# A change to a kernel

A Trainium2 kernel in raw Bass. Each change is traced through the code before it is run; then its result is given, and at the end why.

## The inputs

From the reference program:

~~~python
D_MODEL = 1024
BATCH = 1
SEQ = 1024
DEPTH = 2
DEC_BATCH = 8
DEC_SEQ = 16
PAST_LEN = 256
CHUNK = 64
QBLOCK = 128
N_GROUPS = 4
GROUP_W = D_MODEL // N_GROUPS
MIX_W = N_GROUPS * GROUP_W
EPS = 1e-6
MLA_H = 4
MLA_DN = 64
MLA_DR = 32
MLA_DV = GROUP_W // MLA_H
MLA_R = 128
ROPE_THETA = 10000.0
DIFF_H = 4
DIFF_DH = GROUP_W // (2 * DIFF_H)
SGU_H = 4
SGU_CHUNK = 128
SGU_DC = GROUP_W // SGU_H
GDN_H = 4
GDN_DK = GROUP_W // GDN_H
GDN_DV = GROUP_W // GDN_H
GDN_CONV = 4
GDN_CHUNK = 64
D_FF = 2816
FFN_CONV = 3
T5_BUCKETS = 32
T5_MAX_DIST = 128
IN_COLS = (MLA_H * (MLA_DN + MLA_DR), MLA_R, MLA_DR,
           2 * DIFF_H * DIFF_DH, 2 * DIFF_H * DIFF_DH, 2 * DIFF_H * DIFF_DH,
           GROUP_W, GROUP_W,
           3 * GROUP_W, GROUP_W, GDN_H, GDN_H)
D_IN = sum(IN_COLS)
kernel_name = 'hybrid_streaming_encoder_step'
~~~

The reference program's inputs, by name, type and shape:

~~~text
x_prompt: float32 [1, 1024, 1024]
x_sample: float32 [8, 16, 1024]
cache_mla_latent: float32 [2, 8, 256, 128]
cache_mla_krope: float32 [2, 8, 256, 32]
cache_diff_k: float32 [2, 8, 256, 4, 2, 32]
cache_diff_v: float32 [2, 8, 256, 4, 64]
state_gdn_conv: float32 [2, 8, 3, 768]
state_gdn_s: float32 [2, 8, 4, 64, 64]
state_ffn_conv: float32 [2, 8, 2, 5632]
t5_table: float32 [32, 4]
final_g: float32 [1024]
norm1_g: float32 [2, 1024]
w_in: float32 [2, 1024, 2856]
mla_lat_g: float32 [2, 128]
mla_w_uk: float32 [2, 128, 4, 64]
mla_w_uv: float32 [2, 128, 4, 64]
diff_lam_q1: float32 [2, 32]
diff_lam_k1: float32 [2, 32]
diff_lam_q2: float32 [2, 32]
diff_lam_k2: float32 [2, 32]
diff_sub_g: float32 [2, 64]
sgu_ln_g: float32 [2, 256]
sgu_ln_b: float32 [2, 256]
sgu_w: float32 [2, 4, 128, 128]
sgu_b: float32 [2, 4, 128]
gdn_conv_w: float32 [2, 4, 768]
gdn_a_log: float32 [2, 4]
gdn_dt_bias: float32 [2, 4]
gdn_norm_g: float32 [2, 64]
w_out: float32 [2, 1024, 1024]
norm2_g: float32 [2, 1024]
ffn_w_up: float32 [2, 1024, 5632]
ffn_conv_w: float32 [2, 3, 5632]
ffn_w_down: float32 [2, 2816, 1024]
~~~

## The kernel

This version passes the check below. Parts that the changes do not touch are left out, as marked.

~~~python
from contextlib import ExitStack, contextmanager
import concourse.bass as bass
from concourse import mybir
F32 = mybir.dt.float32
F32R = mybir.dt.float32r
ALU = mybir.AluOpType
ACT = mybir.ActivationFunctionType
AX_X = mybir.AxisListType.X
P = 128
DEPTH = 2
D_MODEL, SEQ, DEC_BATCH, DEC_SEQ, PAST = 1024, 1024, 8, 16, 256
SAMPLE = DEC_BATCH * DEC_SEQ
TOK = SEQ + SAMPLE
KD = D_MODEL // P
TT = TOK // P
PT_TILES = SEQ // P
NB, BLK = 3, TOK // 3
HEADS, HD = 4, 64
# ... lines 19 to 67 left out
    tiles, ups = [], 0
# ... lines 69 to 78 left out
def build(nc, d):
    top = ExitStack()
    with top:
# ... lines 82 to 85 left out
        def at(name, shape, byte, dtype=F32):
            used[name] = used.get(name, 0) + 1
            size = 4
            for n in shape[1:]:
                size *= n
            byte = int(byte)
            assert byte % 32 == 0 and byte + size <= 4 * slab, (name, byte, size)
            return nc.alloc_sbuf_tensor_at(name if used[name] == 1 else f"{name}_{used[name]}", shape, dtype,
                                           offset=base + byte)
        def R(rows, more=0):
            return 49152 + int(rows * ROW) // 32 * 32 + more
# ... lines 97 to 146 left out
        PS = top.enter_context(nc.psum_tensor("PS", [P, 8, 512], F32))
        keep_names = ("w_in0", "w_in1", "w_hi", "w_lo", "x_moved", "kept_out", "out_done", "y_moved", "split_kept0", "split_kept1", "states_out")
        lsem = [top.enter_context(nc.semaphore(n)) for n in keep_names]
        w_loaded, (w_hid, w_lod, x_moved, kept_out, out_done, y_moved, kept0, kept1, states_out) = lsem[0:2], lsem[2:]
        def C(name):
            return cst[:, CC[name][0]:CC[name][1]]
# ... lines 153 to 157 left out
        def K8(name, rows, a=0, b=None):
# ... lines 159 to 171 left out
        def stage(*names):
            with ExitStack() as st:
                sems = [st.enter_context(nc.semaphore(n)) for n in names]
# ... lines 175 to 252 left out
        def bank(n, b, r=P):
# ... lines 254 to 360 left out
        def mla_stage(l):
# ... lines 362 to 368 left out
            with stage("mla_aux", "prod_ready", "freed_a", "freed_v", "lat_sq_ready", "lat_sum", "lat_ready", "kr_ready",
# ... lines 370 to 419 left out
                def _(act):
# ... lines 421 to 432 left out
                    for n in (0, 1):
                        for b in range(NB):
                            act.wait_ge(ready, (QN + n) * NB + b + 1)
                            for e in range(2):
                                ins = act.mul(qT[0:64, 2 * n + e, b * BLK:(b + 1) * BLK],
# ... lines 438 to 446 left out
                def _(dve):
# ... lines 448 to 474 left out
                    for b in range(NB):
# ... lines 476 to 479 left out
                        for hh in range(HEADS):
                            ins = dve.tensor_tensor(qT[64:96, hh, b * BLK:(b + 1) * BLK],
# ... lines 482 to 502 left out
        def diff_stage(l, bias_p):
            halves = at("split_rows", [P, 2, 2, TOK], R(24), F32R)
# ... lines 505 to 508 left out
            with stage("prod_ready", "freed_a", "dv_ready", "dv_freed", "lam_link", "lam_exp", "lam_dot", "bias_in",
# ... lines 510 to 612 left out
                def _(dve):
# ... lines 614 to 646 left out
                    for n in range(DIFF_TILES):
# ... lines 648 to 650 left out
                        for b in range(NB):
# ... lines 652 to 655 left out
                            ins = dve.tensor_tensor(halves[:, n % 2, 1, cols], src[:, cols],
# ... lines 657 to 664 left out
        def expand_stage(kT, val, lat_s):
            with stage("wide_ready", "wide_freed", "turned") as (block, (wready, wfreed, tready)):
                @block.tensor
                def _(pe):
# ... lines 669 to 677 left out
                    pe.transpose(PS[:, 6, 0:P], latT[:, SM], C("ident")).then_inc(tready, 1)
# ... lines 679 to 706 left out
        def prompt_attention(block, sems, comps, q_of, k_of, v_of, Pb, PTb, stat, bias, o_out, minus_lam=None):
            s_ready, max_done, p_done, r_ready, p_scaled, w_ready, pt_ready, pt_done, av_done, o_done, lnk = sems
            units = [(i, hh) for i in range(PT_TILES) for hh in range(HEADS)]
            U = len(units)
            def S(v, c):
# ... lines 712 to 717 left out
            def _(pe):
# ... lines 719 to 737 left out
                def values(v):
                    i, hh = units[v]
                    pe.wait_ge(pt_done, v + 1)
                    if hh == 0 and i >= 2:
                        pe.wait_ge(o_done, i - 1)
# ... lines 743 to 755 left out
            def _(dve):
# ... lines 757 to 769 left out
                for v in range(U):
# ... lines 771 to 780 left out
                    if comps == 2:
                        dve.wait_ge(p_scaled, v + 1)
                        dve.scalar_tensor_tensor(out=Pb[:, v % 2, 0, 0:n], in0=Pb[:, v % 2, 1, 0:n],
                                                 scalar=stat[:, 2, v, 1:2], in1=Pb[:, v % 2, 0, 0:n],
                                                 op0=ALU.mult, op1=ALU.add).then_inc(w_ready, 1)
# ... lines 786 to 790 left out
            def _(act):
                def copy_turned(v):
# ... lines 793 to 796 left out
                    act.copy(PTb[:, v % 2, 0:P * (i + 1)], PTP[:, 0:P * (i + 1)]).then_inc(pt_done, 1)
                def copy_out(i):
                    act.wait_ge(av_done, HEADS * (i + 1))
                    act.copy(o_out[:, :, i * P:(i + 1) * P],
                             PS[:, 6 + i % 2, 0:256].rearrange("p (t q) -> p t q", t=2)).then_inc(o_done, 1)
                for v in range(U):
                    i, hh = units[v]
                    n = P * (i + 1)
                    for c in range(comps):
# ... lines 806 to 808 left out
                        act.activation(Pb[:, v % 2, c, 0:n], S(v, c)[:, 0:n], ACT.Exp, bias=stat[:, 0, v, c:c + 1],
# ... lines 810 to 818 left out
                copy_out(PT_TILES - 1)
        class GdnStart:
            SEMS = ("zeroed", "s0_in", "moved", "decay_ready")
            LAG = 3
            MASKS = ("ident", "tri64", "neg64", "tri16", "neg16")
# ... lines 824 to 838 stand in the diff
                sp.wait_ge(self.zeroed, 1)
                for r in range(2):
                    rows = slice(64 * r, 64 * r + 64)
                    sp.dma_start(self.Sb[rows, :, :, 64 * r:64 * r + 64], d["c_gs"][l, rows]).then_inc(self.s0_in, 16)
                sp.wait_ge(self.moved, 32)
                sp.wait_ge(self.s0_in, 32)
            def decays(self, pe):
                cols8 = PS[:, 3, 384:384 + 8 * TT].rearrange("p (t c) -> p t c", c=8)
                for lo, hi, tri, blk in ((0, PT_TILES, "tri64", "blk64"), (PT_TILES, TT, "tri16", "blk16")):
                    pe.matmul(cols8[:, lo:hi, 0:4], C(tri), gd[:, lo:hi, :], start=True, stop=True)
                    mm = pe.matmul(cols8[:, lo:hi, 4:8], C(blk), gd[:, lo:hi, :], start=True, stop=True)
                mm.then_inc(self.decay_ready, 1)
            def columns(self, dve, link):
                for e, name in enumerate(self.MASKS):
                    for c in range(2):
                        ch = slice(64 * c, 64 * c + 64)
                        dve.tensor_copy(self.near[ch, e, :], C(name)[ch, ch])
                dve.memset(self.vn[:, :], 0.0)
                dve.memset(self.S[:, :, :, :], 0.0)
# ... lines 858 to 860 left out
        def head_norm_stage(parts, div, eps, prepare=None, sums_of=None, load=None, start=None):
# ... lines 862 to 866 left out
            col = at("head_col", [P, TT, 8], R(28))
            eps_c = at("head_eps", [P, TT, 8], R(28, 288))
            with stage("sq_ready", "sum_ready", "back_ready", "norm_done", "head_link", "recip_done", "root_done",
# ... lines 870 to 897 left out
                def _(act):
# ... lines 899 to 907 left out
                    def root(b):
# ... lines 909 to 914 left out
                        act.copy(inv[0:rows, b, :], PS[0:rows, 3, 0:BLK]).then_inc(row_done, 1)
# ... lines 916 to 949 left out
                def _(dve):
# ... lines 951 to 969 left out
                    def apply(b):
                        for n, (src, scale, gate) in enumerate(parts):
                            u = b * tiles + n
                            dve.wait_ge(back_ready, u + 1)
                            ins = dve.scalar_tensor_tensor(out=part(src, b), in0=part(src, b), scalar=scale,
                                                           in1=PS[:, 4 + u % BACK, 0:BLK], op0=ALU.mult, op1=ALU.mult)
                            if gate is not None:
                                link(ins)
                                dve.wait_ge(silu_done, len(gates))
                                ins = dve.tensor_tensor(part(src, b), part(src, b), part(gate, b), ALU.mult)
                            ins.then_inc(norm_done, 1)
# ... lines 981 to 987 left out
        def diff_gdn_stage(l, bias):
            pad = GDN_TAPS - 1
            W, S0 = conv_rows(GDN_TAPS)
            L = W - pad
# ... lines 992 to 1008 left out
            def S(c):
# ... lines 1010 to 1028 left out
            with stage(*names) as (block, sems):
# ... lines 1030 to 1193 left out
                def _(dve):
                    def attention():
# ... lines 1196 to 1208 left out
                        for v in range(U):
# ... lines 1210 to 1215 left out
                            dve.scalar_tensor_tensor(out=Pb[:, v % 2, 0, 0:n], in0=Pb[:, v % 2, 1, 0:n],
                                                     scalar=stat[:, 2, v, 1:2], in1=Pb[:, v % 2, 0, 0:n],
                                                     op0=ALU.mult, op1=ALU.add).then_inc(w_ready, 1)
# ... lines 1219 to 1227 left out
                    def projection():
                        link = Link(dve, glnk)
                        for t in range(ITEMS):
                            n, j = divmod(t - 26, TILE_ITEMS)
                            if 0 <= n < 6 and j % 2 == 0 and j // 2 < GDN_TAPS:
# ... lines 1233 to 1241 left out
                                else:
                                    ins = dve.scalar_tensor_tensor(out=acc[:, 0:L], in0=r[:, j:j + L], scalar=w,
# ... lines 1244 to 1246 left out
                                    else:
                                        ins.then_inc(cdone, 1)
# ... lines 1249 to 1251 left out
                def _(act):
                    def attention():
# ... lines 1254 to 1260 left out
                        def copy_out(m):
                            pair, i = divmod(m, PT_TILES)
                            act.wait_ge(av_done, 2 * (m + 1))
                            act.copy(d_out[:, pair, i * P:(i + 1) * P], PS[:, 5, 0:P]).then_inc(o_done, 1)
# ... lines 1265 to 1283 left out
                    def projection():
                        for t in range(ITEMS):
# ... lines 1286 to 1289 left out
                            if j == 0 and 0 <= u < GDN_TILES * NB:
# ... lines 1291 to 1297 left out
                                if n >= 6:
                                    act.copy(r[:, b * BLK:(b + 1) * BLK], src).then_inc(fa, 1)
                                elif b < 2:
                                    act.copy(r[:, pad + b * BLK:pad + (b + 1) * BLK], src).then_inc(fa, 1)
                                else:
                                    rest = SEQ - 2 * BLK
                                    act.copy(r[:, pad + 2 * BLK:pad + SEQ], src[:, 0:rest])
                                    act.copy(sample_view(r, GDN_TAPS, pad, DEC_SEQ),
# ... lines 1306 to 1310 left out
        def gdn_mix_stage(l, begun):
            order = [0, 2, 1, 3]
            LAG = begun.LAG
            dc, vn, S, Sb, qd = begun.dc, begun.vn, begun.S, begun.Sb, begun.qd
            near = begun.near
            gb = at("g_wide", [P, HEADS, 64], R(22, 0))
            TF = at("T_last", [P, HEADS, 64], R(22, 1024))
            ec = at("exp_col", [P, TT, 8], R(22, 2336))
            LT = at("decay_gap", [P, HEADS, 64], R(22, 2624))
            LTn = at("decay_gap_strict", [P, HEADS, 64], R(22, 3648))
            Er = at("exp_row", [P, 2, P], R(22, 4672))
            kb = at("k_beta", [P, 256], R(22, 7168))
            kt = at("k_tail", [P, LAG, 256], R(22, 9792))
            kbT = at("k_betaT", [P, 2, P], R(22, 12864))
            N0 = at("N_first", [P, HEADS, 64], R(22, 13888))
# ... lines 1326 to 1332 stand in the diff
            ktm = at("k_tail_masked", [P, DEC_BATCH, 256], R(31.3, 8192))
            ws_rows = at("ws_rows", [P, 256], R(31.3, 16384))
            IDENT, TRI, NEG_ = 0, (3, 1), (4, 2)
# ... lines 1336 to 1347 stand in the diff
                halves = (slice(0, 64), slice(64, 128))
                def levels(k):
                    return 4 if k == 0 else 6
                def tile_of(k):
                    return PT_TILES if k == 0 else k - 1
                def levels_before(k, less):
                    return sum(levels(j) - less for j in range(k))
                def chunks_before(k):
                    return 0 if k == 0 else 2 * k - 1
                def states_before(k):
                    return 0 if k == 0 else ROUNDS + 2 * (k - 1)
                def flat(ap):
                    return ap.rearrange("p o i -> p (o i)")
                def powers(s):
                    return W[:, 1 + s % 2]
                def walk(prep, level, scan):
# ... lines 1364 to 1370 stand in the diff
                                level(k, s)
                            if k >= 1:
                                scan(k - 1, s)
                            if prep_step is not None and k + 1 < TT:
                                prep(k + 1, prep_step)
                @block.sync
                def _(sp):
                    sp.wait_ge(st_done, ROUNDS)
                    for r in range(2):
                        rows = slice(64 * r, 64 * r + 64)
                        sp.dma_start(d["o_gs_s"][l, rows], Sb[rows, :, :, 64 * r:64 * r + 64]).then_inc(states_out, 16)
# ... lines 1382 to 1391 stand in the diff
                    for k in range(TT):
                        pool.wait_ge(gap_exp, k + 1)
                        pool.tensor_tensor(LTn[:, :, :], LT[:, :, :], masked(NEG_[int(k >= 1)]),
                                           ALU.mult).then_inc(gap_masked, 1)
                        pool.wait_ge(gap_masked, 2 * k + 1)
                        pool.tensor_tensor(LT[:, :, :], LT[:, :, :], masked(TRI[int(k >= 1)]),
                                           ALU.mult).then_inc(gap_masked, 1)
                        if k == 1:
                            pool.wait_ge(kb_ready, 1)
                            for b in range(DEC_BATCH):
                                ins = pool.tensor_scalar(ktm[:, b, :], kt[:, 0, :], C("batch_of_row")[:, b:b + 1],
                                                         None, ALU.mult)
                            ins.then_inc(ktm_ready, 1)
                        pool.wait_ge(nt0_done, k + 1)
                        pool.wait_ge(power_done, levels_before(k, 0))
                        pool.tensor_tensor(powers(1)[:, :, 64:128], NT0[:, :, :], masked(IDENT),
                                           ALU.add).then_inc(t1_done, 1)
                @block.tensor
                def _(pe):
                    def prep(k, i):
                        t = tile_of(k)
                        cols = slice(t * P, (t + 1) * P)
                        if i == 0:
                            pe.wait_ge(g_wide_ready, k + 1)
                            if k >= 1:
                                pe.wait_ge(n0_done, k)
# ... lines 1418 to 1427 left out
                        elif i == 1:
                            if k >= 1:
                                pe.wait_ge(qk_done, k)
# ... lines 1431 to 1450 left out
                        else:
                            pe.wait_ge(nt0_done, k + 1)
                            pe.wait_ge(qk_done, k + 1)
# ... lines 1454 to 1458 left out
                    def level(k, s):
                        L = levels(k)
                        pe.wait_ge(power_done, levels_before(k, 0) + s)
                        if s == 0:
                            pe.wait_ge(nt0_done, k + 1)
                            pe.wait_ge(n0_done, k + 1)
                            if k >= 1:
                                pe.wait_ge(n_done, levels_before(k, 1))
                        else:
                            pe.wait_ge(n_done, levels_before(k, 1) + s)
                            pe.wait_ge(t1_done, k + 1)
                        lo = 0 if s <= L - 3 else 64
                        hi = 64 if s == 0 else P
                        for o in range(HEADS):
                            for ch in halves:
                                n = N0[ch, o, :] if s == 0 else N[ch, s % 2, o, :]
                                moved = NT0[ch, o, :] if s == 0 else powers(s)[ch, o, lo:hi]
                                mm = pe.matmul(PS[ch, 5, o * P + lo:o * P + hi], n, moved, start=True, stop=True)
                        mm.then_inc(power_ready, 1)
                        if s < L - 1:
                            for o in range(HEADS):
                                for ch in halves:
                                    n = N0[ch, o, :] if s == 0 else N[ch, s % 2, o, :]
                                    nt = NT0[ch, o, :] if s == 0 else powers(s)[ch, o, 0:64]
                                    mm = pe.matmul(PS[ch, 6, o * 64:(o + 1) * 64], nt, n, start=True, stop=True)
                            mm.then_inc(n_ready, 1)
                    def scan(k, i):
                        v = k % LAG
                        if i == 0:
# ... lines 1488 to 1532 stand in the diff
                                    mm = pe.matmul(PS[:, 0, n * P + 16 * b:n * P + 16 * b + 16], Sb[:, b, n, :],
                                                   wT[:, n, bc], start=True, stop=True)
                            mm.then_inc(ws_ready, 1)
# ... lines 1536 to 1555 stand in the diff
                                    for n in range(2):
                                        mm = pe.matmul(PS[:, half, (2 * (b % 2) + n) * P:(2 * (b % 2) + n + 1) * P],
# ... lines 1558 to 1569 stand in the diff
                def _(act):
                    act.activation(flat(ec), flat(dc), ACT.Exp).then_inc(ec_ready, 1)
                    def prep(k, i):
                        if i == 0:
                            act.wait_ge(dec_ready, k + 1)
                            if k >= 1:
                                act.wait_ge(qd_ready, k)
                            act.activation(flat(Er), PS[:, 3, 256:512], ACT.Exp).then_inc(er_done, 1)
                        elif i == 1:
                            act.wait_ge(gap_arg, k + 1)
                            act.activation(LT[:, :, :], LT[:, :, :], ACT.Exp).then_inc(gap_exp, 1)
                        elif i == 2:
                            act.wait_ge(kbT_ready, k + 1)
                            act.copy(flat(kbT), PS[:, 3, 0:256]).then_inc(kbT_done, 1)
                        elif i == 4:
                            act.wait_ge(n0_ready, k + 1)
                            act.copy(flat(N0), PS[:, 3, 0:256]).then_inc(n0_done, 1)
                    def level(k, s):
                        if s < levels(k) - 1:
                            act.wait_ge(n_ready, levels_before(k, 1) + s + 1)
                            act.copy(flat(N[:, (s + 1) % 2]), PS[:, 6, 0:256]).then_inc(n_done, 1)
                    def scan(k, i):
# ... lines 1592 to 1610 stand in the diff
                    link = Link(dve, lnk)
                    def wide(ap):
                        return ap.unsqueeze(2).to_broadcast([P, HEADS, HD])
                    def by_head(ap):
                        return ap.rearrange("p (m e) -> p m e", m=HEADS)
                    def by_side(ap):
                        return ap.rearrange("p (r n) i -> p r (n i)", r=2)
                    def widen(k):
# ... lines 1619 to 1623 left out
                        for o in range(HEADS):
                            hh = order[o]
                            ins = dve.tensor_copy(gb[:, o, :], gd[:, t, hh:hh + 1].to_broadcast([P, 64]))
                        ins.then_inc(g_wide_ready, 1)
                    widen(0)
                    def prep(k, i):
                        t, v = tile_of(k), k % LAG
                        vq = LAG if k == 0 else v
                        cols = slice(t * P, (t + 1) * P)
                        step = 64 if t < PT_TILES else 16
                        if i == 0:
                            dve.wait_ge(er_done, k + 1)
                            for o in range(HEADS):
                                hh = order[o]
                                ins = dve.tensor_scalar(LT[:, o, :], PS[:, 3, o * 64:(o + 1) * 64], dc[:, t, hh:hh + 1],
                                                        0.0, ALU.subtract, ALU.min)
                            ins.then_inc(gap_arg, 1)
                        elif i == 1:
# ... lines 1642 to 1644 left out
                            k_ps, v_ps = PS[:, 4, 0:256], PS[:, 4, 256:512]
                            link(dve.tensor_tensor(by_head(kb[:, :]), by_head(k_ps), wide(beta[:, t, :]), ALU.mult))
                            dve.tensor_tensor(by_head(kt[:, v, :]), by_head(k_ps), wide(ec[:, t, 4:8]), ALU.mult)
                            dve.tensor_tensor(by_head(sol[:, v, 0, :]), by_head(v_ps), wide(beta[:, t, :]), ALU.mult)
# ... lines 1649 to 1675 stand in the diff
                        dve.wait_ge(power_ready, levels_before(k, 0) + s + 1)
                        got = PS[:, 5, :].rearrange("p (o i) -> p o i", o=HEADS)
                        if s == 0:
                            ins = dve.tensor_copy(powers(1)[:, :, 0:64], got[:, :, 0:64])
                        elif s <= L - 3:
                            b = s % 2
                            kept = W[:, 0:b + 2:b + 1, :, 64:128].rearrange("p z o i -> p o z i")
                            ins = dve.tensor_tensor(powers(s + 1).rearrange("p o (z i) -> p o z i", z=2),
                                                    got.rearrange("p o (z i) -> p o z i", z=2), kept, ALU.add)
                        else:
                            out = TF[:, :, :] if s == L - 1 else powers(s + 1)[:, :, 64:128]
                            ins = dve.tensor_tensor(out, got[:, :, 64:128], powers(s)[:, :, 64:128], ALU.add)
                        ins.then_inc(power_done, 1)
                    def add_round(r):
                        dve.wait_ge(st_ready, r + 1)
                        ps = PS[:, r % 2, :].rearrange("p (b n e) -> p b n e", b=2, n=2)
                        for h in range(2):
                            rows = slice(64 * h, 64 * h + 64)
                            for n in range(2):
                                sb = Sb[rows, 2 * r:2 * r + 2, n, rows]
                                ins = dve.tensor_tensor(sb, sb, ps[rows, :, n, rows], ALU.add)
# ... lines 1697 to 1720 stand in the diff
                            for r in range(2):
                                rows = slice(64 * r, 64 * r + 64)
                                for n in range(2):
# ... lines 1724 to 1732 stand in the diff
            o_hi = at("o_hi", [P, KD, TOK], R(27.5), F32R)
            o_lo = at("o_lo", [P, KD, TOK], R(19.5), F32R)
            sq = (at("out_sq_even", [P, BLK], 13696), at("out_sq_odd", [P, BLK], R(19)))
            gain = G("norm2_g")
            pieces = (o_mla, o_diff, o_sgu, y[:, 0:2, :])
            with stage("prod_ready", "added", "o_high", "o_low", "o_low_pool", "sq_ready", "sq_added", "h_hi") as (
# ... lines 1739 to 1744 left out
                def _(pe):
# ... lines 1746 to 1750 left out
                    for u, (n, b) in enumerate(units):
# ... lines 1752 to 1795 left out
                def _(pool):
                    for b in range(NB):
                        low(pool, 0, b).then_inc(olp, 1)
                    for n in range(KD):
                        w_low(pool, OUT_W + n + 2)
                        if n >= 2:
                            for b in range(NB):
# ... lines 1803 to 1805 left out
                                pool.tensor_tensor(ss[:, b, :], ss[:, b, :], sq[i % 2][:, :], ALU.add).then_inc(sqa, 1)
                @block.vector
                def _(dve):
# ... lines 1809 to 1811 left out
                    for u, (n, b) in enumerate(units):
# ... lines 1813 to 1815 left out
                        dve.tensor_tensor(xs, xs, bank(n, b), ALU.add).then_inc(added, 1)
# ... lines 1817 to 1821 left out
        def ffn_stages(l):
            pad = FFN_TAPS - 1
            W, _ = conv_rows(FFN_TAPS)
            L = W - pad
# ... lines 1826 to 1834 left out
            with stage("aux_in", "up_ready", "up_freed", "down_ready", "added",
# ... lines 1836 to 1988 left out
                def _(dve):
# ... lines 1990 to 2023 left out
                    def convolve(c, t):
# ... lines 2025 to 2032 left out
                        for tap in range(1, FFN_TAPS):
                            for a, b in ((0, L // 2), (L // 2, L)):
                                ins = dve.scalar_tensor_tensor(out=acc[:, a:b], in0=row[:, tap + a:tap + b], scalar=w(tap),
# ... lines 2036 to 2058 left out
                    def add(u):
# ... lines 2060 to 2086 left out
        def samples_stage(l, lat_s):
# ... lines 2088 to 2098 left out
            with stage("mla_q_ready", "mla_q_out", "mla_s_ready", "mla_max_done", "mla_p_done", "mla_pn_done",
# ... lines 2100 to 2248 left out
                def _(dve):
# ... lines 2250 to 2279 left out
                    def diff():
# ... lines 2281 to 2286 left out
                        for t in range(2):
                            for hc in range(4):
                                ins = dve.tensor_scalar(
# ... lines 2290 to 2513 left out
def layouts(a):
# ... lines 2515 to 2519 left out
    def tiled(w):
        L, K, N = w.shape
# ... lines 2522 to 2528 left out
    cols = [q[..., 0:64].reshape(DEPTH, D_MODEL, 256), q[..., 64:96].reshape(DEPTH, D_MODEL, P),
            swapped(q[..., 64:96]).reshape(DEPTH, D_MODEL, P), w[:, :, 384:512], kr, swapped(kr), zero,
            w[:, :, 544:800], w[:, :, 800:1056], w[:, :, 1312:1568], w[:, :, 1824:2592], w[:, :, 2592:2848]]
# ... lines 2532 to 2585 left out
    row, col = i[:, None], i[None, :]
# ... lines 2587 to 2593 left out
        same = row // w_ == col // w_
# ... lines 2595 to 2668 left out
~~~

## The check

Each version is built for the chip and then run in the instruction-level simulator with its race detector on. The run must end, and the outputs must be finite and agree with the reference within bounds. A version can fail by a data race, a semaphore race, a deadlock, NaN or inf, wrong values, a read of memory that it has not written, or a refusal by the build. The simulator fills memory that was never written with NaN and refuses most reads of bytes that still belong to an earlier tile. The race detector takes semaphore waits and drains, with what follows from them, as order. Queue order serves between TensorE's matmuls and transposes, except in the row-tile case below; on another engine it does not order a compute instruction's write after an earlier compute instruction's read, whatever the distance. It also counts as data races, when nothing orders them, two engines on one PSUM bank and 32-partition quadrant, reads included; two matmuls from different row tiles of one tiling mode into one bank and quadrant; and two Pool instructions in which different Q7 cores both read or both write the same 16 partitions, the cores being counted from each operand's start partition. A wait on an engine's compute instruction covers its earlier compute instructions. Most reads of SBUF or PSUM bytes last written under another tensor's name are refused, padding included.

## Change 1, to the kernel above

~~~diff
--- before.py
+++ after.py
@@ -824,15 +824,14 @@
             def __init__(self):
                 self.dc = at("decay_col", [P, TT, 8], R(22, 2048))
                 self.vn = at("v_new", [P, 256], R(22, 39680))
-                self.S = at("S", [P, 2, 2, P], R(22, 40704))
+                self.S = at("S", [P, 2, 2, 64], R(22, 40704))
                 self.Sb = at("gdn_Sb", [P, DEC_BATCH, 2, P], R(31.3))
-                self.qd = at("q_decayed", [P, self.LAG + 1, 2, 2, P], R(20))
+                self.qd = at("q_decayed", [P, self.LAG + 1, 2, P], R(20))
                 self.near = at("chunk_masks", [P, 5, 64], R(22, 5696))
             def take(self, sems):
                 self.zeroed, self.s0_in, self.moved, self.decay_ready = sems
             def clear(self, pool):
                 pool.memset(self.Sb[:, :, :, :], 0.0).then_inc(self.zeroed, 1)
-                pool.memset(self.qd[:, :, :, :, :], 0.0)
             def load(self, sp):
                 sp.dma_start(x[:, :, :], x_keep).then_inc(self.moved, 16)
                 sp.dma_start(gate_b[:, :, :], gate_keep).then_inc(self.moved, 16)
@@ -1326,7 +1325,7 @@
             NT0 = at("NT_first", [P, HEADS, 64], R(22, 15936))
             N = at("N_power", [P, 2, HEADS, 64], R(22, 17984))
             W = at("NT_and_T", [P, 3, HEADS, P], R(22, 20032))
-            QK = at("QKT", [P, LAG, HEADS, P], R(22, 26176))
+            QK = at("QKT", [P, LAG, HEADS, 64], R(22, 26176))
             sol = at("sol", [P, LAG, 2, 256], R(22, 32320))
             wT = at("wT", [P, 2, P], R(22, 38464))
             gl = at("g_last", [P, LAG, 2, 8], R(22, 39488))
@@ -1336,12 +1335,12 @@
             names = ("g_wide_ready", "dec_ready", "ec_ready", "er_done",
                      "gap_arg", "gap_exp", "gap_masked", "kv_ready", "kb_ready", "qd_ready", "kbT_ready", "kbT_done",
                      "gk_ready", "nt0_done", "qk_done", "n0_ready", "n0_done", "power_ready", "power_done", "n_ready",
-                     "n_done", "t1_done", "rhs_ready", "sol_done", "wT_ready", "wT_done", "ws_ready", "ws_copied",
+                     "n_done", "t1_done", "rhs_ready", "sol_done", "wT_done", "ws_ready", "ws_copied",
                      "ws_turned", "vn_done", "st_ready", "st_done", "o_ready", "o_done", "ktm_ready", "blanked", "gdn_link")
             with stage(*names) as (block, sems):
                 (g_wide_ready, dec_ready, ec_ready, er_done, gap_arg, gap_exp,
                  gap_masked, kv_ready, kb_ready, qd_ready, kbT_ready, kbT_done, gk_ready, nt0_done, qk_done, n0_ready,
-                 n0_done, power_ready, power_done, n_ready, n_done, t1_done, rhs_ready, sol_done, wT_ready, wT_done,
+                 n0_done, power_ready, power_done, n_ready, n_done, t1_done, rhs_ready, sol_done, wT_done,
                  ws_ready, ws_copied, ws_turned, vn_done, st_ready, st_done, o_ready, o_done, ktm_ready, blanked,
                  lnk) = sems
                 ROUNDS = DEC_BATCH // 2
@@ -1364,7 +1363,7 @@
                     for i in range(5):
                         prep(0, i)
                     for k in range(TT + 1):
-                        for s, prep_step in enumerate((1, 2, 3, None, 4, None, None)):
+                        for s, prep_step in enumerate((1, 2, 3, None, 4, None)):
                             if s == 0 and k + 1 < TT:
                                 prep(k + 1, 0)
                             if k < TT and s < levels(k):
@@ -1382,10 +1381,9 @@
                     sp.wait_ge(st_done, states_before(TT))
                     for r in range(2):
                         rows = slice(64 * r, 64 * r + 64)
-                        sp.dma_start(d["o_gs_p"][l, rows], S[rows, 0, :, 64 * r:64 * r + 64]).then_inc(states_out, 16)
+                        sp.dma_start(d["o_gs_p"][l, rows], S[rows, 0, :, :]).then_inc(states_out, 16)
                 @block.gpsimd
                 def _(pool):
-                    pool.memset(QK[:, :, :, :], 0.0).then_inc(blanked, 1)
                     pool.memset(W[:, 0, :, 64:128], 0.0).then_inc(blanked, 1)
                     def masked(e):
                         return near[:, e, :].unsqueeze(1).to_broadcast([P, HEADS, 64])
@@ -1488,45 +1486,51 @@
                             pe.wait_ge(power_done, levels_before(k + 1, 0))
                             pe.wait_ge(kb_ready, k + 1)
                             if k >= 1:
-                                pe.wait_ge(sol_done, k)
+                                pe.wait_ge(o_done, k)
+                                pe.wait_ge(st_done, states_before(k))
+                            for c, ch in enumerate(halves):
+                                for n in range(2):
+                                    for r, rows in enumerate(halves):
+                                        hh = 2 * n + r
+                                        mm = pe.matmul(PS[rows, c, n * 64:(n + 1) * 64], sol[ch, v, 1, hh * HD:(hh + 1) * HD],
+                                                       TF[ch, 2 * r + n, :], start=True, stop=True)
+                            mm.then_inc(rhs_ready, 1)
                             for o in range(HEADS):
                                 hh = order[o]
                                 for ch in halves:
-                                    mm = pe.matmul(PS[ch, 7, hh * P:(hh + 1) * P], TF[ch, o, :],
-                                                   sol[ch, v, :, hh * HD:(hh + 1) * HD], start=True, stop=True)
+                                    mm = pe.matmul(PS[ch, 7, hh * HD:(hh + 1) * HD], TF[ch, o, :],
+                                                   sol[ch, v, 0, hh * HD:(hh + 1) * HD], start=True, stop=True)
                             mm.then_inc(rhs_ready, 1)
-                        elif i == 1:
-                            pe.wait_ge(sol_done, k + 1)
-                            if k >= 1:
-                                pe.wait_ge(o_done, k)
-                            for n in range(2):
-                                mm = pe.transpose(PS[:, 2, 256 + n * P:256 + (n + 1) * P],
-                                                  sol[:, v, 1, n * P:(n + 1) * P], C("ident"))
-                            mm.then_inc(wT_ready, 1)
-                        elif i < 6 and k >= 1:
-                            c = (i - 2) // 2
-                            ch = slice(64 * c, 64 * c + 64)
-                            if i % 2 == 0:
+                        elif i < 5 and k >= 1:
+                            c = (i - 1) // 2
+                            ch = halves[c]
+                            if i % 2 == 1:
                                 if c == 0:
                                     pe.wait_ge(wT_done, k + 1)
                                     pe.wait_ge(qd_ready, k + 1)
+                                    pe.wait_ge(sol_done, k + 1)
                                 pe.wait_ge(st_done, states_before(k) + c)
                                 for n in range(2):
-                                    mm = pe.matmul(PS[ch, 0, n * P:(n + 1) * P], wT[:, n, ch], S[:, c, n, :],
-                                                   start=True, stop=True)
+                                    for r, rows in enumerate(halves):
+                                        mm = pe.matmul(PS[ch, r, n * 64:(n + 1) * 64], wT[rows, n, ch], S[rows, c, n, :],
+                                                       start=True, stop=True)
                                 mm.then_inc(ws_ready, 1)
                                 for n in range(2):
-                                    pe.matmul(PS[:, 2, n * P:(n + 1) * P], S[:, c, n, :], qd[:, v, c, n, :],
-                                              start=(c == 0 and n == 0), stop=False, skip_group_check=True)
+                                    for rows in halves:
+                                        pe.matmul(PS[rows, (2, 7)[c], n * 64:(n + 1) * 64], S[rows, c, n, :],
+                                                  qd[rows, v, n, ch], start=(n == 0), stop=False, skip_group_check=True)
                             else:
                                 pe.wait_ge(vn_done, chunks_before(k) + c + 1)
                                 for n in range(2):
-                                    mm = pe.matmul(PS[:, 1, n * P:(n + 1) * P], kt[ch, v, n * P:(n + 1) * P],
-                                                   vn[ch, n * P:(n + 1) * P], start=True, stop=True)
+                                    for r, rows in enumerate(halves):
+                                        hh = slice(n * P + 64 * r, n * P + 64 * r + 64)
+                                        mm = pe.matmul(PS[rows, 1, n * 64:(n + 1) * 64], kt[ch, v, hh], vn[ch, hh],
+                                                       start=True, stop=True)
                                 mm.then_inc(st_ready, 1)
-                        elif i == 2:
+                        elif i == 1:
                             pe.wait_ge(wT_done, 1)
                             pe.wait_ge(qd_ready, 1)
+                            pe.wait_ge(sol_done, 1)
                             for b in range(DEC_BATCH):
                                 bc = slice(16 * b, 16 * b + 16)
                                 for n in range(2):
@@ -1536,20 +1540,21 @@
                             for b in range(DEC_BATCH):
                                 bc = slice(16 * b, 16 * b + 16)
                                 for n in range(2):
-                                    pe.matmul(PS[:, 2, n * P + 16 * b:n * P + 16 * b + 16], Sb[:, b, n, :],
-                                              qd[:, LAG, 0, n, bc], start=(b == 0 and n == 0), stop=False,
+                                    col = n * 64 + 16 * (b % 4)
+                                    pe.matmul(PS[:, (2, 7)[b // 4], col:col + 16], Sb[:, b, n, :],
+                                              qd[:, LAG, n, bc], start=(b % 4 == 0 and n == 0), stop=False,
                                               skip_group_check=True)
-                        elif i == 3:
+                        elif i == 2:
                             pe.wait_ge(ws_copied, 1)
                             for n in range(2):
                                 mm = pe.transpose(PS[:, 1, n * P:(n + 1) * P], ws_rows[:, n * P:(n + 1) * P], C("ident"))
                             mm.then_inc(ws_turned, 1)
-                        elif i < 6:
-                            if i == 4:
+                        elif i < 5:
+                            if i == 3:
                                 pe.wait_ge(vn_done, 1)
                                 pe.wait_ge(ktm_ready, 1)
                             for half in range(2):
-                                r = 2 * (i - 4) + half
+                                r = 2 * (i - 3) + half
                                 if r >= 2:
                                     pe.wait_ge(st_done, r - 1)
                                 for b in (2 * r, 2 * r + 1):
@@ -1558,12 +1563,14 @@
                                                        ktm[:, b, n * P:(n + 1) * P], vn[:, n * P:(n + 1) * P],
                                                        start=True, stop=True)
                                 mm.then_inc(st_ready, 1)
-                        if i == 6:
-                            for r in range(2):
-                                for n in range(2):
-                                    mm = pe.matmul(PS[64 * r:64 * r + 64, 2, n * P:(n + 1) * P],
-                                                   vn[:, n * P + 64 * r:n * P + 64 * r + 64], QK[:, v, 2 * r + n, :],
-                                                   start=False, stop=True, skip_group_check=True)
+                        if i == 5:
+                            pe.wait_ge(vn_done, chunks_before(k + 1))
+                            for n in range(2):
+                                for c, r in ((0, 0), (1, 1), (0, 1), (1, 0)):
+                                    hh = slice(n * P + 64 * r, n * P + 64 * r + 64)
+                                    mm = pe.matmul(PS[halves[r], (2, 7)[c], n * 64:(n + 1) * 64], vn[halves[c], hh],
+                                                   QK[halves[c], v, 2 * r + n, :], start=False, stop=True,
+                                                   skip_group_check=True)
                             mm.then_inc(o_ready, 1)
                     walk(prep, level, scan)
                 @block.scalar
@@ -1592,19 +1599,18 @@
                         t = tile_of(k)
                         v = k % LAG
                         if i == 0:
-                            act.wait_ge(rhs_ready, k + 1)
-                            act.copy(sol[:, v, :, :].rearrange("p k (h e) -> p h k e", h=HEADS),
-                                     PS[:, 7, :].rearrange("p (h k e) -> p h k e", h=HEADS, k=2)).then_inc(sol_done, 1)
-                        elif i == 1:
-                            act.wait_ge(wT_ready, k + 1)
-                            act.copy(flat(wT), PS[:, 2, 256:512]).then_inc(wT_done, 1)
-                        elif i == 2 and k == 0:
+                            act.wait_ge(rhs_ready, 2 * k + 1)
+                            act.copy(wT[:, :, :].rearrange("p n (c i) -> p n c i", c=2),
+                                     PS[:, 0:2, 0:P].rearrange("p c (n i) -> p n c i", n=2)).then_inc(wT_done, 1)
+                            act.wait_ge(rhs_ready, 2 * k + 2)
+                            act.copy(sol[:, v, 0, :], PS[:, 7, 0:256]).then_inc(sol_done, 1)
+                        elif i == 1 and k == 0:
                             act.wait_ge(ws_ready, 1)
                             act.copy(ws_rows[:, :], PS[:, 0, 0:256]).then_inc(ws_copied, 1)
-                        elif i == 6:
+                        elif i == 5:
                             act.wait_ge(o_ready, k + 1)
-                            act.copy(y[:, 0:2, t * P:(t + 1) * P],
-                                     PS[:, 2, 0:256].rearrange("p (n i) -> p n i", n=2)).then_inc(o_done, 1)
+                            act.copy(y[:, 0:2, t * P:(t + 1) * P].rearrange("p n (c i) -> p n c i", c=2),
+                                     PS[:, 2:8:5, 0:P].rearrange("p c (n i) -> p n c i", n=2)).then_inc(o_done, 1)
                     walk(prep, level, scan)
                 @block.vector
                 def _(dve):
@@ -1649,27 +1655,21 @@
                             dve.tensor_tensor(by_head(sol[:, v, 1, :]), by_head(kb[:, :]), wide(ec[:, t, 0:4]), ALU.mult
                                               ).then_inc(kb_ready, 1)
                         elif i == 2:
-                            for c in range(2 if t < PT_TILES else 1):
-                                ch = slice(64 * c, 64 * c + 64) if t < PT_TILES else slice(0, P)
-                                dve.tensor_tensor(qd[:, vq, c, :, ch], y[:, 0:2, cols][:, :, ch], Er[:, :, ch], ALU.mult)
+                            dve.tensor_tensor(qd[:, vq], y[:, 0:2, cols], Er[:, :, :], ALU.mult)
                             dve.tensor_copy(gl[:, v, :, 0:P // step], Er[:, :, :].rearrange(
                                 "p n (c i) -> p n c i", i=step)[:, :, :, step - 1]).then_inc(qd_ready, 1)
                         elif i == 3:
                             dve.wait_ge(gk_ready, k + 1)
                             dve.wait_ge(gap_masked, 2 * k + 2)
                             if k == 0:
-                                dve.wait_ge(blanked, 2)
+                                dve.wait_ge(blanked, 1)
                             else:
                                 dve.wait_ge(t1_done, k)
                             gk = PS[:, 3:5, :]
                             dve.tensor_tensor(by_side(NT0), gk[:, :, 0:P], by_side(LTn), ALU.mult
                                               ).then_inc(nt0_done, 1)
-                            for ch in halves:
-                                ins = dve.tensor_tensor(
-                                    QK[ch, v, :, ch].rearrange("p (r n) i -> p r n i", r=2),
-                                    gk[ch, :, P:2 * P].rearrange("p r (n i) -> p r n i", n=2),
-                                    LT[ch, :, :].rearrange("p (r n) i -> p r n i", r=2), ALU.mult)
-                            ins.then_inc(qk_done, 1)
+                            dve.tensor_tensor(by_side(QK[:, v]), gk[:, :, P:2 * P], by_side(LT), ALU.mult
+                                              ).then_inc(qk_done, 1)
                             widen(k + 1)
                     def level(k, s):
                         L = levels(k)
@@ -1697,24 +1697,23 @@
                         ins.then_inc(st_done, 1)
                     def scan(k, i):
                         v = k % LAG
-                        if k >= 1 and i in (2, 4):
-                            c = i // 2 - 1
-                            ch = slice(64 * c, 64 * c + 64)
+                        if k >= 1 and i in (1, 3):
+                            c = i // 2
+                            ch = halves[c]
                             dve.wait_ge(ws_ready, chunks_before(k) + c + 1)
-                            dve.tensor_tensor(vn[ch, :], sol[ch, v, 0, :], PS[ch, 0, 0:256],
+                            dve.tensor_tensor(vn[ch, :].rearrange("p (n r e) -> p n r e", n=2, r=2),
+                                              sol[ch, v, 0, :].rearrange("p (n r e) -> p n r e", n=2, r=2),
+                                              PS[ch, 0:2, 0:P].rearrange("p r (n e) -> p n r e", n=2),
                                               ALU.subtract).then_inc(vn_done, 1)
-                        elif k >= 1 and i in (3, 5):
+                        elif k >= 1 and i in (2, 4):
                             c = i // 2 - 1
                             dve.wait_ge(st_ready, states_before(k) + c + 1)
-                            for r in range(2):
-                                rows = slice(64 * r, 64 * r + 64)
-                                for n in range(2):
-                                    ins = dve.scalar_tensor_tensor(
-                                        out=S[rows, 1 - c, n, rows], in0=S[rows, c, n, rows],
-                                        scalar=gl[rows, v, n, c:c + 1],
-                                        in1=PS[rows, 1, n * P + 64 * r:n * P + 64 * r + 64], op0=ALU.mult, op1=ALU.add)
+                            for n in range(2):
+                                ins = dve.scalar_tensor_tensor(
+                                    out=S[:, 1 - c, n, :], in0=S[:, c, n, :], scalar=gl[:, v, n, c:c + 1],
+                                    in1=PS[:, 1, n * 64:(n + 1) * 64], op0=ALU.mult, op1=ALU.add)
                             ins.then_inc(st_done, 1)
-                        elif k == 0 and i == 3:
+                        elif k == 0 and i == 2:
                             dve.wait_ge(ws_turned, 1)
                             dve.tensor_tensor(vn[:, :], sol[:, v, 0, :], PS[:, 1, 0:256],
                                               ALU.subtract).then_inc(vn_done, 1)
@@ -1724,9 +1723,9 @@
                                     sb = Sb[rows, :, n, rows]
                                     link(dve.tensor_tensor(sb, sb, gl[rows, v, n, :].unsqueeze(2
                                                            ).to_broadcast([64, 8, 64]), ALU.mult))
-                        elif k == 0 and i in (4, 5):
-                            add_round(2 * (i - 4))
-                            add_round(2 * (i - 4) + 1)
+                        elif k == 0 and i in (3, 4):
+                            add_round(2 * (i - 3))
+                            add_round(2 * (i - 3) + 1)
                     walk(prep, level, scan)
         def out_stage(l):
             units = [(n, b) for n in range(KD) for b in range(NB)]
~~~

### Trace

1. The hunks, in order.
- `GdnStart`: `S` becomes [P,2,2,64], `qd` becomes [P,4,2,P]; the Pool memset of `qd` goes.
- `QK` becomes [P,3,4,64].
- `wT_ready` is dropped.
- `walk`: 6 steps per tile instead of 7.
- State store reads `S[rows, 0, :, :]`; the `QK` memset and one `blanked` increment go.
- PE `scan`: `wT` comes from 64×64 matmuls into banks 0/1; `sol` into bank 7, columns 0:256; `rhs_ready` rises twice per tile; `ws` goes to bank r; the output accumulates in banks (2,7)[c]; state goes to bank 1; steps are renumbered; sample output is split over banks 2/7.
- Closing step i == 5: new `vn_done` wait, matmuls with K = 64.
- ACT `scan`: new copies of `wT`, `sol`, `y`.
- DVE `prep`: single writes of `qd` and `QK`; `blanked` wait is 1.
- DVE `scan`: `vn` from banks 0:2, `S` update on 128 partitions, steps renumbered.

2. Space and first writes. All three tensors shrink. `qd[:, vq]` and `QK[:, v]` are each written whole by one DVE instruction before `qd_ready` and `qk_done`. The PE waits on `qd_ready` at i == 1. The `qk_done` wait for tile k stands in PE `prep`, earlier on the queue. `S` is zeroed in `columns`. The removed `qd` memset carried no increment. `blanked` now gets one increment and is awaited at 1.

3. Walk. TT = 9, `levels` is 4 or 6, s runs 0..5, so level 5 and scan step 5 both still run. The guard is `if k < TT and s < levels(k)`. Iteration k = 9 therefore runs only `scan(8, s)`, with no `level` and no `prep`.

4. Counts.
- `rhs_ready`: tile 0 gives 1, 2; tile 8 gives 17, 18; ACT waits 2k+1 and 2k+2.
- `vn_done`: 1 for the sample, two per prompt tile, 17 in all. `chunks_before(k + 1)` is 1, 3, …, 17.
- `st_done`: 4 + 2·8 = 20 = `states_before(9)`. The new wait `states_before(k)` is 4 at k = 1 and 18 at k = 8, produced in the previous iteration.
Every wait can be met.

5. Values.
- `wT`: `sol.T @ TF[ch, 2r+n]` is the transpose of the old product. `order[2r+n]` gives 0, 2, 1, 3 for (r,n) = (0,0), (0,1), (1,0), (1,1), which equals `hh = 2n+r`.
- The copy maps bank c, column n·64+i to `wT[p, n, c·64+i]`.
- `vn` is viewed (n r e) against bank r, column n·64+e, which agrees.
- Accumulation: the Trainium skill, "PSUM — Partial Sum Buffer", says a first matmul clears the written-bits of the bank on the quadrants it writes. Here `start=(n == 0)` fires once per half of the partitions; n = 1 finds clear bits and overwrites; step 5 adds.
- In the sample, b = 0 and b = 4 with n = 0 clear banks 2 and 7; columns n·64+16·(b%4) fill 0:128.
The arithmetic matches the old version.

6. Operands. Matmul operands share start partitions 0 or 64, and outputs start at 0 or 64. Each DVE instruction has at most one PSUM input. `PS[:, 2:8:5, 0:P]` steps 2560 elements inside the 4096-element row, so it stays in the partition.

7. Two engines on one bank.
- Banks 0/1 at i == 0: the last DVE reads precede `st_done`, awaited at `states_before(k)`.
- `ws` writes follow `wT_done`.
- State writes to bank 1 follow `vn_done`.
- The c = 1 `ws` writes follow `st_done` + 1.
- Bank 7: the write at i == 0 follows `o_done`; the output writes follow `sol_done` k+1, awaited at c == 0.
- Bank 2 follows `o_done` as well.
- Sample: bank 0 after `wT_done` 1, bank 1 after `ws_copied`, rounds after `vn_done` 1.
Each pair has its wait.

8. SBUF reuse. ACT overwrites `wT` after `rhs_ready`, which covers earlier PE reads. `sol[:, v, 0]` is overwritten after 2k+2. `vn` is overwritten after `ws_ready` of tile k, issued after step 5 of tile k−1. The `qd` slot of tile k−2 is rewritten after DVE has waited on `power_ready` of later levels. DVE `prep` lines 1642 to 1644 are left out.

9. Row tiles in banks 0 and 1. The row tile follows the operands' start partition. Bank 0 receives only row tile 0 in the 64×64 mode. Bank 1 receives row tile 1, except the c = 0 state matmuls (`kt[0:64]`). Those wait on `vn_done`, which follows `ws_ready`, and the next row-tile-1 write waits on `st_done`, which follows their `st_ready`. Both sides are fenced.

10. Row tiles in bank 2. At i == 1, `S[rows]` writes `PS[rows, 2]`, so row tile 1 writes partitions 64:128. At i == 5, (c,r) = (0,1) writes the same partitions from row tile 0. Between them, i == 2 raises `st_ready`, DVE raises `st_done`, and the PE waits for it at i == 3. That wait orders the pair.

11. Row tiles in bank 7. At i == 3, `S[0:64, 1, n]` (row tile 0, K = 64, M = 64) writes `PS[0:64, 7, n*64:…]`. These matmuls come after `mm.then_inc(ws_ready, 1)` and carry no increment. At i == 5, (c,r) = (1,0) writes `PS[0:64, 7, n*64:…]` from `vn[64:128]`, row tile 1, same tile size. The Trainium skill, "PSUM — Partial Sum Buffer", says different row tiles may not reach one bank at once and software must synchronise them. Does a wait lie between the two?
- Tiles 1 to 7 (iterations 2 to 8): `level(k, 5)` waits `power_done` ≥ `levels_before(k, 0) + 5`. That follows `power_ready` of `level(k, 4)`, issued after `scan(k-1, 3)`, so it covers the i == 3 matmuls.
- Tile 0: the earlier writes use all 128 rows, another tiling mode, and `st_done` waits lie between.
- Tile 8 (iteration 9): no `level` runs. The PE's only waits after i == 3 are `vn_done` ≥ 15+1+1 = 17 at i == 4 and `vn_done` ≥ `chunks_before(9)` = 17 at i == 5. Increment 17 follows `ws_ready` 17, raised by a matmul issued before the bank 7 writes. The `st_ready` of i == 4 leads to `st_done` 20, which only SP awaits.
For tile 8 nothing but queue order stands between the row-tile-0 and row-tile-1 writes to bank 7, partitions 0:64, and queue order does not count across row tiles.

12. Remaining places. Bank 7 at i == 0 of the next tile (row tile 0 on 0:64 after row tile 1) is fenced by `o_done`. The state store waits `st_done` 20 and reads slot 0, which c = 1 writes last. The `y` copy waits `o_ready`, raised by the last matmul of step 5.

13. Weighing. Counts, first writes, operands and values close. One fault remains, and it is missing on every schedule: on the last tile of `gdn_mix_stage`, layer 0, the `S`·`qd` matmuls from row tile 0 and the `vn`·`QK` matmuls from row tile 1 write bank 7, partitions 0:64, with no semaphore between them. The forecast is a data race there.

Verdict before the run: it fails with a data race (chance of passing: 14 in 100).

### Result

The version failed with a data race.

~~~text
PsumBankConflict: PSUM bank conflict (core 0): PE WRITE(PS) and the earlier PE WRITE(PS) both use PSUM bank 7, partitions 0-31, and nothing orders them: the earlier instruction is PE instruction #4467 and engine PE is only synchronized with PE instructions through #4464. PSUM collision: two Tensor Engine matmuls from different row tiles (stationary operands at SBUF partitions 0 and 64, tiling mode 64x64) write the same PSUM bank quadrant (partitions 0-63 and 0-63) without ordering. The PE array runs different row tiles of one tiling mode concurrently; on trn2 this is NRT error 1004 (PSUM_COLLISION) at 4 or more fp32 columns per matmul and silently wrong sums at 1-2 columns.
Prior Instruction I-8847 :  PE Matmult out=[dt.float32@PS_set+3648:[[4096, 64], [1, 64]]] in=[dt.float32@q_decayed_6583_set+704:[[1024, 64], [1, 64]], dt.float32@S_6581_set+192:[[256, 64], [1, 64]]] start_tensor_calc=False stop_tensor_calc=False tile_size=(64, 64) tile_position=(0, 0) 
Current Instruction I-8858 :  PE Matmult out=[dt.float32@PS_set+3584:[[4096, 64], [1, 64]]] in=[dt.float32@QKT_6818_set+49664:[[768, 64], [1, 64]], dt.float32@v_new_6580_set+16384:[[256, 64], [1, 64]]] start_tensor_calc=False stop_tensor_calc=True tile_size=(64, 64) tile_position=(64, 0) 
~~~

## Trying a fix

Step 11 found this. PS+3648, S+192 and q_decayed+704 are its tile 8 writer (c = 1, n = 1); PS+3584 and v_new+16384 are (c, r) = (1, 0). PE is synchronized only through #4464, before #4467. Step 5 must await the st_done that follows step 4's st_ready.

~~~diff
--- before.py
+++ after.py
@@ -1566,4 +1566,5 @@
                         if i == 5:
                             pe.wait_ge(vn_done, chunks_before(k + 1))
+                            pe.wait_ge(st_done, states_before(k + 1))
                             for n in range(2):
                                 for c, r in ((0, 0), (1, 1), (0, 1), (1, 0)):
~~~

The st_ready of step 4 is issued after the bank 7 matmuls of step 3, and DVE raises st_done only after it, so the new wait orders both writes. Its counts are 4 for the sample, then 6 to 20, all raised by DVE at step 4, which needs nothing from PE step 5. No deadlock follows. Bank 2 is already fenced at step 3. The remaining risk is a second fault after this last tile or in a left-out line. Chance of passing: 88 in 100.

The patched version passed the check.

The run confirms that the `st_done` wait closes the reported conflict, and the check finds no second fault behind it; the patched version was not run on a chip. It cures the fault with real order. It gives up an overlap: the closing products now also wait for the DVE's last state update of the tile, where an increment on the last c == 1 `S`·`qd` matmul would order the pair alone. No other printed place needs mending.

## Why change 1 failed

The rule comes from the message: matmuls from different row tiles of one tiling mode must be ordered on a bank quadrant. The Trainium skill, "PSUM — Partial Sum Buffer", agrees. Disjoint columns do not help, since the quadrant is shared. In the kernel before the change these products contracted over all 128 rows, which is one row tile, so queue order served.

On a chip an overlap gives error 1004 at 64 columns; whether they overlap despite the DVE round trip between them was not run.

The trace in hindsight. Step 11 decided it, by the real cause, and the patched version's pass bears it out. The message names n = 1 against n = 0, a pairing that step 11 left general. Step 8 rested partly on left-out DVE `prep` lines, and the `o_done` and `st_done` waits that step 7 names at i == 0 stand under `if k >= 1`, so it did not cover the first writes of tile 0 to banks 0, 1, 2 and 7, whose order after the earlier stage depends on the left-out `stage` code. "Layer 0" in step 13 is likely; the message does not name the layer. The trace named no second fault, and the run showed none.

To carry over. When matmuls from different row tiles of one tiling mode write one PSUM bank and quadrant, accumulating or not, as after splitting a 128-row matmul into 64-row tiles, list each bank quadrant's writers by operand start partition and find a wait or drain that orders those of different row tiles. Check the last trip of a pipelined walk separately, since waits borrowed from the next tile's work are absent there.
